# A change to a kernel

A Trainium2 kernel in raw Bass. Each change is traced through the code before it is run; then its result is given, and at the end why.

## The inputs

From the reference program:

~~~python
D_MODEL = 1024
BATCH = 1
SEQ = 256
DEPTH = 2
SSD_EXPAND = 2
SSD_INNER = SSD_EXPAND * D_MODEL
SSD_HEAD_DIM = 64
SSD_HEADS = SSD_INNER // SSD_HEAD_DIM
SSD_GROUPS = 4
SSD_STATE = 128
SSD_CONV = 5
SSD_CHUNK = 128
SSD_CONV_CH = SSD_INNER + 2 * SSD_GROUPS * SSD_STATE
DIFF_HEAD_DIM = 64
DIFF_HEADS = D_MODEL // (2 * DIFF_HEAD_DIM)
DIFF_WIDTH = DIFF_HEADS * 2 * DIFF_HEAD_DIM
Q_BLOCK = 128
ROPE_THETA = 10000.0
MEM_TOKENS = 256
CROSS_HEADS = 4
CROSS_HEAD_DIM = D_MODEL // CROSS_HEADS
CROSS_WIDTH = CROSS_HEADS * CROSS_HEAD_DIM
N_BRANCH = 3
IN_COLS = (SSD_INNER + SSD_CONV_CH + 2 * SSD_HEADS + 4 * DIFF_WIDTH
           + 2 * CROSS_WIDTH + N_BRANCH * D_MODEL)
DEEPNORM_ALPHA = (2 * DEPTH) ** 0.25
DEEPNORM_BETA = (8 * DEPTH) ** -0.25
NORM_EPS = 1e-5
N_META = 16
CONV_GROUPS = 8
CONV_GROUP_DIM = 64
D_CONV = CONV_GROUPS * CONV_GROUP_DIM
CONV_WIDTH = 3
MLA_HEADS = 8
QK_NOPE = 64
QK_ROPE = 32
V_HEAD = 64
Q_LORA = 256
KV_LORA = 128
NEG_INF = -1e30
def setup_inputs(seed=0):
    out = dict(first_inputs(seed))
    for name, value in second_inputs(seed + 1).items():
        if name != "x":
            out[name + "_2"] = value
    return out
def setup_inputs(seed=0):
    import zlib
    import numpy as np
    out = dict(_drawn_inputs(seed))
    spreads = {}
    factors = {'mem': 6.403,
     'conv_b': 8.0,
     'd_skip': 8.0,
     'ssd_norm_w': 8.0,
     'diff_lam': 8.0,
     'diff_norm_w': 8.0,
     'w_mem_kv': 6.037,
     'w_br_cross': 6.103,
     'gate_b': 8.0,
     'ln_g': 3.697,
     'ln_b': 3.611,
     'mix_b_gate_2': 8.0,
     'q_norm_g_2': 8.0,
     'kv_norm_g_2': 8.0}
    for name, (base, spread) in spreads.items():
        noise = np.random.default_rng([zlib.crc32(name.encode()), seed]).standard_normal(out[name].shape)
        drawn = base * np.exp(spread * noise) if base else spread * noise
        out[name] = __import__('jax').numpy.asarray(drawn.astype(out[name].dtype))
    for name, factor in factors.items():
        out[name] = (out[name] * factor).astype(out[name].dtype)
    return out
~~~

## The kernel

This version passes the check below. Parts that the changes do not touch are left out, as marked.

~~~python
import math
from contextlib import ExitStack
import concourse.bass as bass
from concourse import mybir
import numpy as np
F32 = mybir.dt.float32
F32R = mybir.dt.float32r
I32 = mybir.dt.int32
ACT = mybir.ActivationFunctionType
ALU = mybir.AluOpType
AXX = mybir.AxisListType.X
ds = bass.ds
P = 128
D = 1024
KT = D // P
# ... lines 16 to 18 left out
TOK2 = META + SEQ
TOK_TILES = [(0, 128), (128, 128), (256, 16)]
SSD_INNER, SSD_HEADS, GROUPS, HEADS_PER_GROUP = 2048, 32, 4, 8
# ... lines 22 to 45 left out
PB_CONVB, PB_NORM, PB_GATE, PB_LNG, PB_LNB, PB_DNW = 0, 24, 40, 64, 72, 80
PB_ROWS = 81
PA_ROWS = CONV_TAPS * CONV_TILES
PC_LNG, PC_LNB, PC_GATE, PC_CONV, PC_QN, PC_KVN = 0, 24, 48, 64, 76, 78
PC_ROWS = 79
K_ID = 0
K_MU = K_ID + P
K_ML = K_MU + 2 * P
K_ONES = K_ML + 2 * P
K_MEAN = K_ONES + P
K_ROT2 = K_MEAN + P
K_COS2 = K_ROT2 + QD
K_SIN2 = K_COS2 + TOK2
K_CAUS = K_SIN2 + TOK2
K_CAUS2 = K_CAUS + 3 * P
K_INV = K_CAUS2 + TOK2
K_EPS = K_INV + 1
K_SIGN = K_EPS + 3
K_SUB = K_SIGN + 1
K_COLS = K_SUB + P
EARLY_LOADS, LATE_LOADS = 7, 13
RAW = 2
# ... lines 68 to 74 stand in the diff
A_Q, B_Q, C_Q, D_Q = 0, 16, 32, 40
A_H, B_H, C_H, D_H = 0, 32, 64, 76
BASE2_Q, BASE2_H = DEPTH * L1_Q, SETUP_H + DEPTH * L1_H
L2_Q, L2_H = 46, 92
DN_Q = 11
M1_Q, M3_Q, M4_Q, M5_Q, F2_Q = 17, 21, 25, 27, 29
M1_H, M3_H, M4_H, M5_H, F2_H = 26, 34, 54, 62, 66
SCRATCH = 10368
UNITS1, UNITS_A, TURNS = 2 * L1_Q, 32, 30
# ... lines 84 to 98 left out
def constants():
    c = np.zeros((P, K_COLS), np.float32)
    r, q = np.arange(P)[:, None], np.arange(P)[None, :]
    c[:, K_ID:K_ID + P] = r == q
# ... lines 103 to 105 left out
    c[:, K_MEAN:K_MEAN + P] = 1.0 / D
    c[:, K_SUB:K_SUB + P] = 1.0 / (SUB * P)
    c[:, K_EPS], c[:, K_EPS + 1], c[:, K_EPS + 2] = 4 * NORM_EPS, 16 * NORM_EPS, NORM_EPS
    def rot(first, width, n):
        m = np.zeros((n, n), np.float32)
        h = width // 2
        for s in range(first, n, width):
# ... lines 113 to 122 left out
        at = NOPE + h * (ROPE // 2)
# ... lines 124 to 132 left out
def build(nc, a):
    ctx = ExitStack()
    with ctx:
# ... lines 136 to 145 left out
        const = sb("const", [P, K_COLS])
        xT = sb("xT", [P, KT, TOK2])
# ... lines 148 to 178 left out
        ps = [ctx.enter_context(nc.psum_tensor(f"ps{i}", [P, 512], F32)) for i in range(8)]
        def view(buf, at, n, w):
            return buf[:, at:at + n * w].rearrange("p (n w) -> p n w", w=w)
        ident = const[:, K_ID:K_ID + P]
        ones = const[:, K_ONES:K_ONES + P]
        mu, ml = const[:, K_MU:K_MU + 2 * P], const[:, K_ML:K_ML + 2 * P]
# ... lines 185 to 256 left out
        squares = cut(KT, TOK2)
        x_sum, off_sum, sq_sum = cut(2, TOK2), cut(1, TOK2)[:, 0, :], cut(2, TOK2)
        off2, rstd, rstd_in = cut(1, TOK2)[:, 0, :], cut(1, TOK2)[:, 0, :], cut(1, TOK2)[:, 0, :]
# ... lines 260 to 279 left out
        hi_ready = sem("weights_hi_ready")
        lo_ready = sem("weights_lo_ready")
        gd = sem("tile_done")
        gf = [sem(f"bank_free{i}") for i in range(2)]
        out_done = sem("out_done")
        params_in = sem("params_in")
        names = ("idle_ready skip_ready mem_turned mem_ready x_turned xT_ready rows_turned rows_free late_turned late_free dt_hi_ready dt_lo_ready x_hi_ready mem_hi_ready rope_ready x_ready dt_done dt_pre dt_exp a_ready row_done row_hi row_ready cum_ready sel_ready rows_cleared first_tap conv_acc "
                 "conv_tanh conv_ready xs_turned xdt_ready cb_done bc_done expo_ready decay_ready w_ready y_done "
                 "y_gated y_squared sq_added ssq_done ssd_sum ssd_rs ssd_ready "
# ... lines 289 to 295 stand in the diff
        S = {n: sem(n) for n in names.split()}
        block = ctx.enter_context(nc.Block())
        def rows(w):
            return w.rearrange("l (k p) c -> l p k c", p=P)
        W = {n: rows(a[n]) for n in ("w_in", "w_mem_kv", "w_br_ssd", "w_br_diff", "w_br_cross", "w_out",
                                     "ffn1_w_up_2", "ffn1_w_down_2", "ffn2_w_up_2", "ffn2_w_down_2", "mix_w_in_2", "w_uq_2",
                                     "w_ukv_2", "w_br_conv_2", "w_br_mla_2", "w_o_2")}
        def wcols(name, l, k0, nk, c, n):
            return W[name][ds(l, 1), :, k0:k0 + nk, ds(c, n)].rearrange("l p k c -> p (l k) c")
        @block.sync
        def _(sp):
            def const_cols(c, n, s):
                sp.dma_start(const[:, c:c + n], a["constants"][:, c:c + n]).then_inc(s, 16)
            def load(s, dst, src):
                sp.dma_start(dst, src).then_inc(s, 16)
            def spread(src):
                return src.unsqueeze(0).to_broadcast([P, src.shape[0]])
            const_cols(K_ID, P, ident_in)
            load(pos_in, pos_i, spread(a["positions"][0]))
            const_cols(K_INV, 5, pos_in)
            for src, dst, s in ((a["mem"][0], mem_tok, mem_in), (a["x"][0], x_tok, x_in)):
                for h in range(2):
                    c = slice(h * (D // 2), (h + 1) * (D // 2))
# ... lines 319 to 358 left out
            for l in range(DEPTH):
                L = l * L1_Q
                for g in range(GROUPS):
# ... lines 362 to 368 left out
                    if g == 0:
                        if l == 0:
                            sp.wait_ge(S["mem_ready"], 4)
                        else:
                            sp.wait_ge(S["merged_ready"], l * 4)
# ... lines 374 to 432 left out
        def _(pool):
            def add_bias(NL, n):
                pool.wait_ge(S["bias_ready"], NL + 1)
                pool.wait_ge(S["x_ready"], NL * KT + KT + KT)
                for o in range(KT):
                    x = xT[:, o, TOK2 - n:TOK2]
                    m = pool.tensor_tensor(x, x, norm_bias[:, o:o + 1].to_broadcast([P, n]), ALU.add)
                m.then_inc(S["x_full"], 1)
# ... lines 441 to 464 left out
        def _(pe):
            mm = pe.matmul
            def bank(T, k):
                pe.wait_ge(gf[k % 2], T + k // 2 + 1)
            def tile(T, k, out, pairs):
                bank(T, k)
# ... lines 471 to 478 left out
            def passes(out, s, j, x, xj, first, last):
                wh, wl, xh, xl = w_hi[:, s, j, :], w_lo[:, s, j, :], x[0][:, xj, :], x[1][:, xj, :]
                mm(out, wh, xh, start=first, stop=False)
                mm(out, wh, xl, start=False, stop=False)
                return mm(out, wl, xh, start=False, stop=last)
            def proj(Q, T, k, p, x, n=SEQ, j0=0, nk=KT, own=None):
                if own is None:
                    bank(T, k)
# ... lines 487 to 495 left out
            def first_three(Q, T, x, ready, n):
                for o in range(2):
                    bank(T, o)
# ... lines 499 to 506 left out
                        mm(out, w_lo[:, o, j, :], x[0][:, j, :], start=False, stop=False)
                    pe.wait_ge(S["x_ready"], ready + j + 1)
                    for o, out in enumerate(outs):
                        m = mm(out, w_hi[:, o, j, :], x[1][:, j, :], start=False, stop=(j == KT - 1))
                        if j == KT - 1:
                            m.then_inc(gd, 1)
            def mean_tiles(NL, n):
                pe.wait_ge(S["x_summed"], NL + 1)
                mm(ps[2][:, 0:n], const[:, K_SUB:K_SUB + P], x_sum[:, 0, 0:n], start=True, stop=True).then_inc(S["mean_done"], 1)
# ... lines 516 to 534 stand in the diff
            def last_sums(T, NL, n):
                off_part(T, 6, n)
                square_part(NL, 6, n)
# ... lines 538 to 543 stand in the diff
            def turn_tokens(tok, banks, arrived, turned):
                for b in range(4):
                    if b % 2 == 0:
                        pe.wait_ge(arrived[b // 2], 16)
                    for f in range(2 * b, 2 * b + 2):
                        for t in range(2):
                            m = pe.transpose(banks[b][:, (f % 2) * SEQ + t * P:(f % 2) * SEQ + (t + 1) * P],
                                             tok[:, t, f * P:(f + 1) * P], ident)
                    m.then_inc(S[turned], 1)
# ... lines 553 to 561 left out
            def turn_rows():
                pe.wait_ge(rows_in, 16 * EARLY_LOADS)
                at = 0
                for rows_x, n in ((rows_a, PA_ROWS), (rows_b, PB_ROWS)):
                    for l in range(DEPTH):
                        m = pe.transpose(ps[5][:, at:at + n], rows_x[0:n, l, :], const[0:n, K_ID:K_ID + n])
                        at += n
                m.then_inc(S["rows_turned"], 1)
            def turn_late():
                pe.wait_ge(late_rows_in, 16 * 7)
                for l in range(DEPTH):
                    pe.transpose(ps[4][:, l * PC_ROWS:(l + 1) * PC_ROWS], rows_c[0:PC_ROWS, l, :], const[0:PC_ROWS, K_ID:K_ID + PC_ROWS])
                for f in range(KT):
                    m = pe.transpose(ps[4][:, SEQ + f * META:SEQ + (f + 1) * META], meta_tok[0:META, 0, f * P:(f + 1) * P],
                                     const[0:META, K_ID:K_ID + META])
                m.then_inc(S["late_turned"], 1)
            def first_tile():
                bank(0, 0)
# ... lines 580 to 593 left out
            for l in range(DEPTH):
                L, LH = l * L1_Q, l * L1_H + SETUP_H
                def dt_tiles():
                    pe.wait_ge(S["dt_lo_ready"], l + 1)
                    for t in range(2):
                        out = ps[2 + t][:, 0:64]
                        for j in range(KT):
                            xh, xl = [x[:, j, META + t * P:META + (t + 1) * P] for x in (x_hi, x_lo)]
                            wh, wl = [w[:, ds(l, 1), j, :].rearrange("p a c -> p (a c)") for w in (w_dt_hi, w_dt_lo)]
# ... lines 603 to 606 left out
                def cumulate():
                    pe.wait_ge(S["a_ready"], l + 1)
                    for d, t, parts in ((0, 0, ((tri_le, 0),)), (0, 1, ((ones, 0), (tri_le, 1))),
                                        (1, 1, ((tri_ge, 1),)), (1, 0, ((ones, 1), (tri_ge, 0)))):
                        c = slice(d * SSD_HEADS, (d + 1) * SSD_HEADS)
# ... lines 612 to 614 left out
                    fwd, bwd = slice(0, SSD_HEADS), slice(SSD_HEADS, 2 * SSD_HEADS)
# ... lines 616 to 764 left out
                with pe.Fori(0, 4) as i:
                    Q, T = L + i * 2 + C_Q, LH + i * 3 + C_H
                    for u in range(2):
                        for o in range(2):
# ... lines 769 to 771 left out
                            for j in range(KT):
                                if j % 4 == 0:
                                    pe.wait_ge(S["y_split"], l * 8 + (2 * u + j // 4 + 1))
                                m = passes(ps[o][:, 0:SEQ], 2 * u + o, j, y1, KT * u + j, u + j == 0, u == 1 and j == KT - 1)
                            m.then_inc(gd if u else S["branch_part"], 1)
                    for b in (2, 3):
                        for o in range(2):
                            bank(T, 2 * b - 2 + o)
                            split(Q, 2 * b + o)
                            for j in range(KT):
                                if o == 0 and j % 4 == 0:
                                    pe.wait_ge(S["y_split"], l * 8 + (2 * b + j // 4 + 1))
                                m = passes(ps[o][:, 0:SEQ], (2 * b + o) % PARTS, j, y1, KT * b + j, j == 0, j == KT - 1)
                            m.then_inc(gd, 1)
                def project_out(Q, T, NL, x, n, merged, other_bank=0, heads=2):
                    pe.wait_ge(S["merged_ready"], merged + 3)
# ... lines 788 to 794 left out
                    pe.wait_ge(S["merged_ready"], merged + 4)
# ... lines 796 to 831 left out
            for l in range(DEPTH):
# ... lines 833 to 844 left out
                mm(ps[4][0:QD, 0:TOK2], const[0:QD, K_ROT2:K_ROT2 + QD], kr_raw[0:QD, :], start=True,
# ... lines 846 to 848 left out
                with pe.Fori(0, 4) as i:
# ... lines 850 to 877 left out
                    for h in range(2):
# ... lines 879 to 883 left out
                        for kt, at, n in ((0, 2 * P, P), (1, TOK2 + P, P), (2, 2 * TOK2 - P, META)):
                            m = pe.transpose(b[0:n, at:at + META], p_h2[0:META, h, kt * P:kt * P + n], const[0:META, K_ID:K_ID + META])
# ... lines 886 to 889 left out
                    for h in range(2):
                        r, c = slice(h * VH, (h + 1) * VH), slice(h * VH, (h + 1) * VH)
                        mm(ps[2][r, 0:TOK2], v2_tok[:, 0, c], pT[:, h, 0:TOK2], start=True, stop=False, skip_group_check=True)
                        mm(ps[2][r, P:TOK2], v2_tok[:, 1, c], pT[:, h, TOK2:2 * TOK2 - P], start=False, stop=False,
                           skip_group_check=True)
                        m = mm(ps[2][r, 2 * P:TOK2], v2_tok[0:META, 2, c], pT[0:META, h, 2 * TOK2 - P:2 * TOK2 - P + META],
                               start=False, stop=True, skip_group_check=True)
                    m.then_inc(S["pv2_done"], 1)
                for i in range(2):
                    Q, T = L + i + M4_Q, LH + i * 4 + M4_H
                    pe.wait_ge(S["mla_ready"], l * 4 + 4)
                    for k in range(8):
                        p, b = 2 * (k // 4) + k % 2, k // 2 % 2
                        if i == 0 and k < 2:
                            bank(T, k)
# ... lines 905 to 911 left out
            for j in range(KT):
                pe.wait_ge(S["x_out"], j + 1)
                for t in range(2):
                    m = pe.transpose(out_bank[2 * (j // 4) + t][:, j % 4 * P:(j % 4 + 1) * P], xT[:, j, META + t * P:META + (t + 1) * P], ident)
# ... lines 916 to 918 left out
        def _(act):
            def fn(out, in_, f, **kw):
                return act.activation(out, in_, f, **kw)
            def copy(out, in_, scale=1.0):
                return act.activation(out, in_, ACT.Copy, scale=scale)
            def done(T, k):
# ... lines 925 to 934 left out
            def split_after(Q, T, k, p):
                done(T, k)
                split(Q, p)
            def root_table():
                fn(stats[:, 56:57], const[:, K_ONES:K_ONES + 1], ACT.Sqrt)
            def first_squares(NL, b_col, params, n):
                copy(norm_bias[:, :], params[:, ds(b_col, KT)]).then_inc(S["bias_ready"], 1)
                c = slice(TOK2 - n, TOK2)
                for h in range(2):
                    act.wait_ge(S["centred"], NL * 2 + h + 1)
                    t = slice(2 * h, 2 * h + 2)
                    fn(squares[:, t, 0:n], xT[:, t, c], ACT.Square).then_inc(S["sq_ready"], 1)
            def square(T, o, n):
                act.wait_ge(gf[o % 2], T + o // 2 + 2)
# ... lines 949 to 958 stand in the diff
                for o in range(KT):
                    act.wait_ge(S["ln_scaled"], NL * KT + o + 1)
                    fn(x_hi[:, o, c], xT[:, o, c], ACT.Identity, bias=norm_bias[:, o:o + 1]).then_inc(S["x_hi_ready"], 1)
            taps, pb_, pc_ = [t[:, :, :].rearrange("p l n -> p (l n)") for t in (pa_all, pb_all, pc_all)]
            def pair(bank):
                return bank[:, :].rearrange("p (f s) -> p f s", f=2)
            for b in range(4):
                act.wait_ge(S["mem_turned"], b + 1)
                copy(mem_hi[:, 2 * b:2 * b + 2, :], pair(mem_banks[b])).then_inc(S["mem_hi_ready"], 1)
            act.wait_ge(S["angles_ready"], 1)
            fn(sinT[:, :], red[:, 0, :], ACT.Sin, scale=const[:, K_SIGN:K_SIGN + 1])
            fn(cosT[:, :], red[:, 1, :], ACT.Sin).then_inc(S["rope_ready"], 1)
# ... lines 971 to 990 left out
            def small_params():
                act.wait_ge(params_in, 16 * 4)
                fn(neg_a[:, :, :], neg_a[:, :, :], ACT.Exp).then_inc(S["nega_exp"], 1)
                copy(head_sel[2 * SSD_HEADS:P, :], const[2 * SSD_HEADS:P, K_ID:K_ID + SSD_HEADS])
                for r in (0, SSD_HEADS):
                    m = copy(head_sel[r:r + SSD_HEADS, :], const[r:r + SSD_HEADS, K_ID + r:K_ID + r + SSD_HEADS])
                m.then_inc(S["sel_ready"], 1)
                act.wait_ge(S["lam_dot"], 1)
                fn(stats[:, 4:8], stats[:, 0:4], ACT.Exp).then_inc(S["lam_exp"], 1)
            def x_copy(b):
                act.wait_ge(S["x_ready"], KT)
                copy(xT[:, 2 * b:2 * b + 2, META:TOK2], pair(x_banks[b])).then_inc(S["xT_ready"], 1)
            def late_copies():
# ... lines 1004 to 1007 left out
                copy(xT[:, :, 0:META], meta)
# ... lines 1009 to 1012 left out
            for l in range(DEPTH):
                L, LH = l * L1_Q, l * L1_H + SETUP_H
                turned_layers = l + 1
                for g in range(GROUPS):
                    Q, T, G = L + g * 4 + A_Q, LH + g * 8 + A_H, l * GROUPS + g
                    def conv_tanh(j):
# ... lines 1019 to 1021 left out
                        fn(xbc_t[:, j % 2, :], xbc[:, j, :], ACT.Tanh).then_inc(S["conv_tanh"], 1)
                    zeros = view(const, K_CAUS2, 6, 2)
                    copy(conv_in[:, :, 0:2], zeros)
                    copy(conv_in[:, :, 2 + SEQ:4 + SEQ], zeros)
                    for j in range(6):
                        done(T, j)
                        bank = {2: ps[6], 3: ps[5]}.get(j, ps[j % 2]) if g == 0 else ps[j % 2]
                        copy(conv_in[:, j, 2:2 + SEQ], bank[:, 0:SEQ]).then_inc(gf[j % 2], 1)
                        act.drain()
                        first = g * 4 + j if j < 4 else g + 16 + 4 * (j - 4)
                        fn(xbc[:, j, :], conv_in[:, j, 0:SEQ], ACT.Identity, scale=taps[:, ds(l * PA_ROWS + first, 1)],
                           bias=pb_[:, ds(l * PB_ROWS + first + PB_CONVB, 1)]).then_inc(S["first_tap"], 1)
# ... lines 1034 to 1043 left out
                        if g == 0 and j == 2:
                            act.wait_ge(S["dt_pre"], l + 1)
                            fn(dt_x[:, 2, :], dt_x[:, 1, :], ACT.Exp).then_inc(S["dt_exp"], 1)
                    def z_tile(j):
                        done(T, 6 + j)
# ... lines 1049 to 1051 left out
                        fn((z_t if j < 2 else xbc_t)[:, j % 2, :], ps[j % 2][:, 0:SEQ], ACT.Tanh, scale=0.5).then_inc(gf[j % 2], 1)
# ... lines 1053 to 1064 left out
                    cuts = ((0, 0, slice(0, 256), slice(0, 256)), (0, 1, slice(256, 384), slice(128, 256)),
                            (1, 0, slice(384, 512), slice(256, 384)), (1, 1, slice(512, 768), slice(256, 512)))
                    def decays(j):
# ... lines 1068 to 1075 left out
                        fn(decay[:, j % 4, :], expo[:, j % 2, :], ACT.Exp, scale=-1.0).then_inc(S["decay_ready"], 1)
                    def gate(j):
                        done(T, 10 + j)
                        fn(gate1[:, ds(g * 6 + j, 1), :].rearrange("p a s -> p (a s)"), ps[j % 2][:, 0:SEQ], ACT.Tanh, scale=0.5,
                           bias=pb_[:, ds(l * PB_ROWS + g * 6 + (PB_GATE + j), 1)]).then_inc(gf[j % 2], 1)
                        split(Q, 10 + j + 4)
                    def square_y(p):
# ... lines 1083 to 1085 left out
                        fn(y_sq[:, p % 2, :], y_ssd[:, g * 4 + p, :], ACT.Square).then_inc(S["y_squared"], 1)
# ... lines 1087 to 1101 left out
                def y_first(c):
                    copy(y_hi[:, 4 * c:4 * c + 4, :], y_all[:, 4 * c:4 * c + 4, :]).then_inc(S["y_hi_ready"], 1)
                for i in range(4):
# ... lines 1105 to 1128 left out
                    def exps(h):
                        for c in range(2):
                            b = 2 * h + c
                            act.wait_ge(S["s_max"], N * 4 + b + 1)
                            for t in range(2):
                                m = fn(prob[b][:, t, :], ps[2 + b][:, t * SEQ:(t + 1) * SEQ], ACT.Exp,
                                       bias=stats[:, 2 * b + t:2 * b + t + 1], accum_out=stats[:, 8 + 2 * b + t:9 + 2 * b + t])
# ... lines 1136 to 1157 left out
                    for e in range(2):
                        done(T, 12 + e)
                        fn(dg[:, e, :], ps[e][:, 0:SEQ], ACT.Tanh, scale=0.5).then_inc(S["dg_tanh"], 1)
# ... lines 1161 to 1167 left out
                    fn(cg_t[:, 0, :], ps[0][:, 0:SEQ], ACT.Tanh, scale=0.5).then_inc(S["cg_tanh"], 1)
                    split(Q, 18)
                    act.wait_ge(S["pv_done"], N + 1)
                    fn(o_sq, ps[2][:, :], ACT.Square).then_inc(S["o_squared"], 1)
# ... lines 1172 to 1176 left out
                    fn(cg_t[:, 1, :], ps[1][:, 0:SEQ], ACT.Tanh, scale=0.5).then_inc(S["cg_tanh"], 1)
# ... lines 1178 to 1183 left out
                    fn(o_rs, o_rs2, ACT.Sqrt).then_inc(S["o_rsq"], 1)
                    if i == 0:
                        fn(rs_ssd[:, 1, :], rs_ssd[:, 0, :], ACT.Sqrt, scale=1.0 / SSD_INNER,
                           bias=const[:, K_EPS + 2:K_EPS + 3]).then_inc(S["ssd_rs"], 1)
                for i in range(4):
                    Q, T = L + i * 2 + C_Q, LH + i * 3 + C_H
                    for o in range(2):
                        act.wait_ge(S["branch_part"], l * 8 + i * 2 + (o + 1))
# ... lines 1192 to 1199 left out
                    act.wait_ge(S["merged_sum"], l * 4 + i + 1)
                    copy(x_hi[:, ds(i * 2, 2), META:TOK2], m_sum).then_inc(S["merged_hi"], 1)
# ... lines 1202 to 1211 left out
            def feed_forward(f, Q, T, NL, b_col, size, final=False):
                def hidden_hi(i, j):
                    act.wait_ge(gf[j], T + i * 2 + 3)
                    copy(h_hi[:, ds(i * 2 + j, 1), 0:size].rearrange("p a s -> p (a s)"), ff_h[:, j, 0:size]).then_inc(S["h_hi_ready"], 1)
                for j in range(2):
                    done(T, j)
                    fn(ff_t[:, j, 0:size], ps[j][:, 0:size], ACT.Tanh, scale=0.5).then_inc(S["ff_tanh"], 1)
# ... lines 1219 to 1224 left out
                with act.Fori(1, FT // 2) as i:
                    for j in range(2):
                        done(T + i * 2, j)
                        fn(ff_t[:, j, 0:size], ps[j][:, 0:size], ACT.Tanh, scale=0.5).then_inc(S["ff_tanh"], 1)
# ... lines 1229 to 1249 left out
            for l in range(DEPTH):
# ... lines 1251 to 1254 left out
                def evac(T, k, out, scale=1.0, m=P, bank=None):
                    done(T, k)
                    copy(out, (bank or ps[k % 2])[0:m, 0:TOK2], scale).then_inc(gf[k % 2], 1)
# ... lines 1258 to 1262 left out
                fn(lat_sq, lat_raw, ACT.Square).then_inc(S["lat_squared"], 1)
# ... lines 1264 to 1269 left out
                fn(lat_rs[:, 0:2, :], lat_rs[:, 0:2, :], ACT.Sqrt).then_inc(S["lrs_ready"], 1)
# ... lines 1271 to 1275 left out
                for i in range(4):
                    Q, T, N = L + i + M3_Q, LH + i * 5 + M3_H, l * 4 + i
                    def gate(j):
                        done(T, 6 + j)
                        fn(gate2[:, i * 4 + j, 0:size], ps[j % 2][:, 0:size], ACT.Tanh, scale=0.5,
                           bias=pc_[:, ds(row + i * 4 + (PC_GATE + j), 1)]).then_inc(gf[j % 2], 1)
# ... lines 1282 to 1315 left out
                    copy(y2_hi[:, ds(i + 4, 1), :].rearrange("p a s -> p (a s)"), ps[2][:, 0:TOK2]).then_inc(S["mla_hi"], 1)
                    split(Q, 7)
                for q in range(4):
# ... lines 1319 to 1321 left out
                    act.wait_ge(S["merged_sum"], l * 4 + q + (4 * DEPTH + 1))
                    copy(x_hi[:, 2 * q:2 * q + 2, TOK2 - size:TOK2], m_sum2[:, :, 0:size]).then_inc(S["merged_hi"], 1)
# ... lines 1324 to 1337 left out
            for o in range(KT):
                act.wait_ge(S["ln_scaled"], (4 * DEPTH - 1) * KT + o + 1)
                fn(xT[:, o, META:TOK2], xT[:, o, META:TOK2], ACT.Identity, bias=norm_bias[:, o:o + 1]).then_inc(S["x_out"], 1)
# ... lines 1341 to 1343 left out
        def _(v):
            tt, ts, stt = v.tensor_tensor, v.tensor_scalar, v.scalar_tensor_tensor
            taps, pb_, pc_ = [t[:, :, :].rearrange("p l n -> p (l n)") for t in (pa_all, pb_all, pc_all)]
            def done(T, k):
# ... lines 1348 to 1354 left out
            def wide(x, n):
                return x.unsqueeze(1).to_broadcast([x.shape[0], n, x.shape[1]])
            def split(Q, p):
                v.wait_ge(hi_ready, 4 * Q + p + 1)
                tt(w_lo[:, p % PARTS, :, :], raw_at(slot_of(Q, p))[:, :, (p % 2) * P:(p % 2 + 1) * P], wh_f[:, p % PARTS, :, :],
                   ALU.subtract).then_inc(lo_ready, 1)
# ... lines 1361 to 1367 left out
            ts(an, red[:, 2, :], const[:, K_INV:K_INV + 1], None, ALU.mult)
# ... lines 1369 to 1372 left out
            for c in (C1, C2, C3):
                v.drain()
                stt(an, red[:, 3, :], -c, an, ALU.mult, ALU.add)
# ... lines 1376 to 1379 left out
            stt(red[:, 1, :], an, math.pi / 2, red[:, 2, :], ALU.add, ALU.add)
            v.drain()
            ts(red[:, 1, :], red[:, 1, :], PI_DOWN, -PI_DOWN, ALU.min, ALU.max).then_inc(S["angles_ready"], 1)
            def pair(bank):
                return bank[:, :].rearrange("p (f s) -> p f s", f=2)
            for b in range(4):
                v.wait_ge(S["mem_hi_ready"], b + 1)
                t = slice(2 * b, 2 * b + 2)
                tt(mem_lo[:, t, :], pair(mem_banks[b]), mem_hi[:, t, :].bitcast(F32), ALU.subtract).then_inc(S["mem_ready"], 1)
            def x_rest(b):
                v.wait_ge(S["x_hi_ready"], 2 * b + 2)
                t = slice(2 * b, 2 * b + 2)
                tt(x_lo[:, t, META:TOK2], pair(x_banks[b]), xh_f[:, t, META:TOK2], ALU.subtract).then_inc(S["x_ready"], 2)
            for b in range(4):
                x_rest(b)
            v.sem_inc(S["x_full"], 1)
            for p in range(PARTS):
                split(0, p)
            def dt_weights(l):
                v.wait_ge(S["dt_hi_ready"], l + 1)
                tt(w_dt_lo[:, l, :, :], w_dt[:, l, :, :], w_dt_hi[:, l, :, :].bitcast(F32), ALU.subtract).then_inc(S["dt_lo_ready"], 1)
# ... lines 1401 to 1406 left out
            def lam_factors():
# ... lines 1408 to 1412 left out
                for l in range(DEPTH):
                    tt(lam[:, l, 0:1], lam[:, l, 2:3], stats[:, 4 + 2 * l:5 + 2 * l], ALU.subtract)
            def meta_rest():
                v.wait_ge(S["late_free"], 1)
                tt(x_lo[:, :, 0:META], xT[:, :, 0:META], xh_f[:, :, 0:META], ALU.subtract)
            dt_weights(0)
            lam_products()
            def sum_tile(T, NL, o, scale, n, third=None):
                if o == 0:
                    v.wait_ge(S["x_full"], NL + 1)
                done(T, o)
                c, p = slice(TOK2 - n, TOK2), (third if third and o == 2 else ps[o % 2])[:, 0:n]
                if o < SUB:
                    stt(xT[:, o, c], xT[:, o, c], scale, p, ALU.mult, ALU.add).then_inc(gf[o % 2], 1)
                else:
                    tt(xT[:, o, c], xT[:, o, c], p, ALU.add).then_inc(gf[o % 2], 1)
            def sum_first(NL, n):
                c = slice(TOK2 - n, TOK2)
                v.drain()
                tt(x_sum[:, :, 0:n], xT[:, 0:2, c], xT[:, 2:4, c], ALU.add)
                v.drain()
                tt(x_sum[:, 0, 0:n], x_sum[:, 0, 0:n], x_sum[:, 1, 0:n], ALU.add).then_inc(S["x_summed"], 1)
            def centre(NL, scale, n):
                c = slice(TOK2 - n, TOK2)
                v.wait_ge(S["mean_done"], NL + 1)
                t = xT[:, SUB:KT, c]
                stt(t, t, scale, wide(ps[2][:, 0:n], KT - SUB), ALU.mult, ALU.subtract)
                for h in range(2):
                    t = xT[:, 2 * h:2 * h + 2, c]
                    tt(t, t, wide(ps[2][:, 0:n], 2), ALU.subtract).then_inc(S["centred"], 1)
                v.drain()
            def sum_squares(NL, n):
                c = slice(TOK2 - n, TOK2)
                v.drain()
                tt(off_sum[:, 0:n], xT[:, 4, c], xT[:, 5, c], ALU.add).then_inc(S["off_summed"], 1)
                v.wait_ge(S["sq_ready"], NL * 6 + 2)
                tt(sq_sum[:, :, 0:n], squares[:, 0:2, 0:n], squares[:, 2:4, 0:n], ALU.add)
                v.drain()
                v.wait_ge(S["sq_ready"], NL * 6 + 4)
                tt(sq_sum[:, :, 0:n], sq_sum[:, :, 0:n], squares[:, 4:6, 0:n], ALU.add)
                v.drain()
# ... lines 1454 to 1479 stand in the diff
                    v.drain()
                    for o in range(4, KT):
# ... lines 1482 to 1501 stand in the diff
                last_split()
            v.wait_ge(tabs_in, 32)
            for l in range(DEPTH):
                L, LH = l * L1_Q, l * L1_H + SETUP_H
                def dt_exponent():
                    bias_l = flat(dt_bias[:, ds(l, 1), :])
                    for t in range(2):
                        v.wait_ge(S["dt_done"], l * 2 + t + 1)
                        tt(dt_x[:, 0, t * 64:(t + 1) * 64], ps[2 + t][:, 0:64], bias_l, ALU.add)
                    v.drain()
                    stt(dt_x[:, 1, :], dt_x[:, 0, :], -1.0, dt_x[:, 0, :], ALU.mult, ALU.min).then_inc(S["dt_pre"], 1)
                def dt_softplus():
                    nega_l = flat(neg_a[:, ds(l, 1), :])
# ... lines 1515 to 1521 left out
                    v.reciprocal(dt_x[:, 3, :], dt_x[:, 3, :])
# ... lines 1523 to 1528 left out
                    for c in (15, 13, 11, 9, 7, 5, 3):
                        v.drain()
                        stt(p_, p_, 1.0 / c, s2, ALU.add, ALU.mult)
                    v.drain()
                    stt(p_, p_, 1.0, s, ALU.add, ALU.mult)
                    ts(dt_x[:, 7, :], dt_x[:, 0, :], 0.0, None, ALU.max)
                    v.drain()
                    stt(flat(dt_tok[:, :, :]), p_, 2.0, dt_x[:, 7, :], ALU.mult, ALU.add)
# ... lines 1537 to 1540 left out
                for g in range(GROUPS):
                    Q, T, G = L + g * 4 + A_Q, LH + g * 8 + A_H, l * GROUPS + g
                    def conv(j):
                        first = g * 4 + j if j < 4 else g + 16 + 4 * (j - 4)
                        v.wait_ge(S["first_tap"], G * 6 + j + 1)
                        c = xbc[:, j, :]
                        tap = lambda n: taps[:, ds(l * PA_ROWS + first + n * CONV_TILES, 1)]
                        for n in range(1, CONV_TAPS):
                            if n > 1:
                                v.drain()
                            m = stt(c, conv_in[:, j, n:n + SEQ], tap(n), c, ALU.mult, ALU.add)
                        m.then_inc(S["conv_acc"], 1)
                    def conv_silu(j):
                        v.wait_ge(S["conv_tanh"], G * 6 + j + 1)
                        stt(xbc[:, j, :], xbc_t[:, j % 2, :], 1.0, xbc[:, j, :], ALU.add, ALU.mult).then_inc(S["conv_ready"], 1)
                    def z_silu_tile(j):
                        read(T, 6 + j)
                        stt(z_silu[:, j, :], (z_t if j < 2 else xbc_t)[:, j % 2, :], 1.0, z_silu[:, j, :], ALU.add, ALU.mult)
# ... lines 1559 to 1571 left out
                    if g == 0:
                        v.wait_ge(S["row_hi"], l + 1)
                        tt(cum_rows[SSD_HEADS:2 * SSD_HEADS, :], ps[3][0:SSD_HEADS, :], cum_rows[0:SSD_HEADS, :].bitcast(F32),
                           ALU.subtract).then_inc(S["row_ready"], 1)
                    for t in range(2):
                        v.wait_ge(S["xs_turned"], G * 2 + t + 1)
                        for d in range(2):
                            first = d * SSD_HEADS + g * HEADS_PER_GROUP
                            dt_wide = dt_tok[:, t, first:first + HEADS_PER_GROUP].unsqueeze(2).to_broadcast([P, HEADS_PER_GROUP, 64])
# ... lines 1581 to 1592 left out
                    def gate_y(p):
                        v.drain()
                        v.wait_ge(S["y_done"], G * 8 + 2 * p + 2)
                        stt(y_tmp, xbc[:, p, :], skip.rearrange("p l t -> p (l t)")[:, ds(l * 16 + (g * 4 + p), 1)],
                            ps[4 + 2 * (p % 2)][:, 0:SEQ], ALU.mult, ALU.add)
                        v.drain()
                        stt(flat(y_ssd[:, ds(g * 4 + p, 1), :]), y_tmp, 0.5, z_silu[:, p, :], ALU.mult,
# ... lines 1600 to 1620 left out
                def y_rest(c):
                    v.wait_ge(S["y_hi_ready"], l * 8 + c + 1)
                    t = slice(4 * c, 4 * c + 4)
                    tt(y_lo[:, t, :], y_all[:, t, :], y_hi[:, t, :].bitcast(F32), ALU.subtract).then_inc(S["y_split"], 1)
# ... lines 1625 to 1627 left out
                for i in range(4):
# ... lines 1629 to 1671 left out
                    def silu_gate(k, e, t_buf, out, ready):
                        v.wait_ge(S[ready], N * 2 + e + 1)
                        stt(out[:, e, :], t_buf[:, e, :], 1.0, ps[k % 2][:, 0:SEQ], ALU.add, ALU.mult).then_inc(gf[k % 2], 1)
# ... lines 1675 to 1698 left out
                    v.reciprocal(o_rs2, o_n).then_inc(S["o_var"], 1)
# ... lines 1700 to 1708 left out
                    stt(flat(y_cross[:, ds(i * 2, 2), :]), ps[4][:, :], 0.5, flat(cg_s), ALU.mult, ALU.mult).then_inc(S["cross_ready"], 1)
# ... lines 1710 to 1713 left out
                for i in range(4):
# ... lines 1715 to 1732 left out
                    tt(m_sum, part[:, 0:2, :], part[:, 4:6, :], ALU.add).then_inc(S["merged_sum"], 1)
                    v.drain()
                    v.wait_ge(S["merged_hi"], l * 4 + i + 1)
                    tt(x_lo[:, ds(i * 2, 2), META:TOK2], m_sum, xh_f[:, ds(i * 2, 2), META:TOK2], ALU.subtract).then_inc(S["merged_ready"], 1)
# ... lines 1737 to 1747 left out
            def feed_forward(f, Q, T, NL, g_col, b_col, size, final=False):
                def gated(i, j):
                    v.wait_ge(S["ff_tanh"], f * FT + i * 2 + j + 1)
                    stt(ff_g[:, j, 0:size], ff_t[:, j, 0:size], 1.0, ps[j][:, 0:size], ALU.add, ALU.mult).then_inc(gf[j], 1)
# ... lines 1752 to 1754 left out
                def hidden_lo(i, j):
                    v.wait_ge(S["h_hi_ready"], f * FT + i * 2 + j + 1)
                    tt(flat(h_lo[:, ds(i * 2 + j, 1), 0:size]), ff_h[:, j, 0:size], flat(hh_f[:, ds(i * 2 + j, 1), 0:size]),
                       ALU.subtract).then_inc(S["h_ready"], 1)
# ... lines 1759 to 1793 left out
            for l in range(DEPTH):
# ... lines 1795 to 1804 left out
                v.reciprocal(lat_rs[:, 0:2, :], lat_rs[:, 0:2, :]).then_inc(S["lvar_ready"], 1)
# ... lines 1806 to 1842 left out
                for i in range(4):
# ... lines 1844 to 1876 left out
                    tt(flat(y2_lo[:, ds(i + 4, 1), :]), ps[2][:, 0:TOK2], flat(mla_f[:, ds(i, 1), :]), ALU.subtract).then_inc(S["mla_ready"], 1)
                    split(Q, 7)
                def merged_rest(q):
                    t = slice(2 * q, 2 * q + 2)
                    v.wait_ge(S["merged_hi"], l * 4 + q + (4 * DEPTH + 1))
                    c = slice(TOK2 - size, TOK2)
                    tt(x_lo[:, t, c], m_sum2[:, :, 0:size], xh_f[:, t, c], ALU.subtract).then_inc(S["merged_ready"], 1)
                for q in range(4):
# ... lines 1885 to 1896 left out
                    tt(m_sum2[:, :, 0:size], part2[:, 0:2, 0:size], part2[:, 2:4, 0:size], ALU.add).then_inc(S["merged_sum"], 1)
# ... lines 1898 to 1934 left out
~~~

## The check

Each version is built for the chip and then run in the instruction-level simulator with its race detector on. The run must end, and the outputs must be finite and agree with the reference within bounds. A version can fail by a data race, a semaphore race, a deadlock, NaN or inf, wrong values, a read of memory that it has not written, or a refusal by the build. The simulator fills memory that was never written with NaN and refuses most reads of bytes that still belong to an earlier tile.

## Change 1, to the kernel above

~~~diff
--- before.py
+++ after.py
@@ -68,7 +68,7 @@
 PARTS = 4
 UNIT_INC = 32
 LO_CREDIT = 3
-WARM = 30
+WARM, WARM_SPREAD = 12, 10
 WARM_MEM, WARM_X, WARM_W = 4, 4, 8
 SETUP_H = 0
 L1_Q, L1_H = 42, 80
@@ -289,7 +289,7 @@
                  "qk_ready s_done s_max p_ready mix_ready mix_turned mixT_ready pv_done o_squared osum_done "
                  "o_var o_rsq att_ready dg_tanh cg_tanh cs_done cs_max cp_ready cn_ready "
                  "cturned cT_ready cpv_done cross_ready "
-                 "y_hi_ready y_split branch_part merged_sum merged_hi merged_ready mean_done centred x_summed off_summed sq_summed sq_ready off_done off_squared var_done var_ready rstd_ready ln_scaled bias_ready x_full "
+                 "y_hi_ready y_split branch_part merged_sum merged_hi merged_ready mean_done centred x_summed off_summed sq_summed sq_ready off_done off_rows_done off_squared var_done var_ready rstd_ready rstd_made rstd_spread ln_scaled bias_ready x_full "
                  "ff_tanh h_hi_ready h_ready down_part mla_weights conv2_made mla_hi lat_squared lsum_done lvar_ready lrs_ready lat_ready "
                  "krot_done kr_ready q_ready s2_done s2_masked s2_max "
                  "lam_dot lam_exp nega_exp angles_ready p2_ready p2_norm p2_turned p2T_ready pv2_done mla_ready x_out out_turned out_copied_act out_copied_dve")
@@ -516,19 +516,26 @@
             def off_first(NL, n):
                 pe.wait_ge(S["off_summed"], NL + 1)
                 mm(ps[4][:, 0:n], const[:, K_MEAN:K_MEAN + P], off_sum[:, 0:n], start=True, stop=False)
+                quarter_sums(2, off_sum[:, 0:n], n, True, False)
+            def quarter_sums(bank, x, n, first, last, done=None):
+                q = n // 4
+                for g in range(4):
+                    m = mm(ps[bank][32 * g:32 * (g + 1), 0:q], const[:, K_MEAN:K_MEAN + 32], x[:, g * q:(g + 1) * q],
+                           start=first, stop=last, skip_group_check=True)
+                    if last:
+                        m.then_inc(S[done], 1)
             def square_first(NL, n):
                 pe.wait_ge(S["sq_summed"], NL + 1)
-                mm(ps[3][:, 0:n], const[:, K_MEAN:K_MEAN + P], sq_sum[:, 0, 0:n], start=True, stop=False)
+                quarter_sums(3, sq_sum[:, 0, 0:n], n, True, False)
             def off_part(T, o, n):
                 read(T, o)
+                quarter_sums(2, xT[:, o, TOK2 - n:TOK2], n, False, o == KT - 1, "off_rows_done")
                 m = mm(ps[4][:, 0:n], const[:, K_MEAN:K_MEAN + P], xT[:, o, TOK2 - n:TOK2], start=False, stop=(o == KT - 1))
                 if o == KT - 1:
                     m.then_inc(S["off_done"], 1)
             def square_part(NL, o, n):
                 pe.wait_ge(S["sq_ready"], NL * 6 + o - 1)
-                m = mm(ps[3][:, 0:n], const[:, K_MEAN:K_MEAN + P], squares[:, o, 0:n], start=False, stop=(o == KT - 1))
-                if o == KT - 1:
-                    m.then_inc(S["var_done"], 1)
+                quarter_sums(3, squares[:, o, 0:n], n, False, o == KT - 1, "var_done")
             def keep_warm(count):
                 for j in range(count):
                     mm(ps[7][:, 0:SEQ], mem_hi[:, j % KT, 0:P], mem_hi[:, j % KT, :], start=True, stop=True)
@@ -538,6 +545,12 @@
                 off_part(T, 7, n)
                 square_part(NL, 7, n)
                 keep_warm(WARM)
+                pe.wait_ge(S["rstd_made"], NL + 1)
+                q = n // 4
+                for g in range(4):
+                    mm(ps[2][:, g * q:(g + 1) * q], const[:, K_ID + 32 * g:K_ID + 32 * g + 1].to_broadcast([P, P]), rstd[:, 0:q],
+                       start=True, stop=True).then_inc(S["rstd_spread"], 1)
+                keep_warm(WARM_SPREAD)
             def idle_products(out, count):
                 for j in range(count):
                     mm(out[:, 0:SEQ], idle[:, 0:P], idle, start=True, stop=True)
@@ -949,10 +962,11 @@
                 fn(squares[:, o, 0:n], xT[:, o, TOK2 - n:TOK2], ACT.Square).then_inc(S["sq_ready"], 1)
             def layer_norm(NL, eps, n, last_split, final=False):
                 c = slice(TOK2 - n, TOK2)
-                act.wait_ge(S["off_done"], NL + 1)
-                fn(off2[:, 0:n], ps[4][:, 0:n], ACT.Square).then_inc(S["off_squared"], 1)
+                q = n // 4
+                act.wait_ge(S["off_rows_done"], 4 * (NL + 1))
+                fn(off2[:, 0:q], ps[2][:, 0:q], ACT.Square).then_inc(S["off_squared"], 1)
                 act.wait_ge(S["var_ready"], NL + 1)
-                fn(rstd_in[:, 0:n], rstd[:, 0:n], ACT.Sqrt, bias=const[:, K_EPS + eps:K_EPS + eps + 1]).then_inc(S["rstd_ready"], 1)
+                fn(rstd_in[:, 0:q], rstd[:, 0:q], ACT.Sqrt, bias=const[:, K_EPS + eps:K_EPS + eps + 1]).then_inc(S["rstd_ready"], 1)
                 if final:
                     return
                 last_split()
@@ -1454,26 +1468,32 @@
                 tt(sq_sum[:, 0, 0:n], sq_sum[:, 0, 0:n], sq_sum[:, 1, 0:n], ALU.add).then_inc(S["sq_summed"], 1)
             def layer_norm(NL, g_col, b_col, params, n, last_split, final=False):
                 c = slice(TOK2 - n, TOK2)
-                def less_offset(o):
-                    t = xT[:, o:o + 2, c]
-                    tt(t, t, wide(ps[4][:, 0:n], 2), ALU.subtract)
+                q = n // 4
+                def less_offset(o, k=2):
+                    t = xT[:, o:o + k, c]
+                    tt(t, t, wide(ps[4][:, 0:n], k), ALU.subtract)
                 def scaled(o):
-                    stt(xT[:, o, c], xT[:, o, c], params[:, ds(g_col + o, 1)], rstd[:, 0:n], ALU.mult,
+                    stt(xT[:, o, c], xT[:, o, c], params[:, ds(g_col + o, 1)], ps[2][:, 0:n], ALU.mult,
                         ALU.mult).then_inc(S["ln_scaled"], 1)
                 def lower(o):
                     v.wait_ge(S["x_hi_ready"], NL * KT + KT + o + 1)
                     stt(x_lo[:, o, c], xT[:, o, c], params[:, ds(b_col + o, 1)], xh_f[:, o, c], ALU.add,
                         ALU.subtract).then_inc(S["x_ready"], 1)
                 v.wait_ge(S["off_squared"], NL + 1)
-                less_offset(0)
-                v.wait_ge(S["var_done"], NL + 1)
-                tt(rstd[:, 0:n], ps[3][:, 0:n], off2[:, 0:n], ALU.subtract).then_inc(S["var_ready"], 1)
-                less_offset(2)
+                v.wait_ge(S["var_done"], 4 * (NL + 1))
+                tt(rstd[:, 0:q], ps[3][:, 0:q], off2[:, 0:q], ALU.subtract).then_inc(S["var_ready"], 1)
+                v.wait_ge(S["off_done"], NL + 1)
+                less_offset(0, 1)
                 v.wait_ge(S["rstd_ready"], NL + 1)
-                v.reciprocal(rstd[:, 0:n], rstd_in[:, 0:n])
+                v.reciprocal(rstd[:, 0:q], rstd_in[:, 0:q]).then_inc(S["rstd_made"], 1)
+                less_offset(1, 1)
                 v.drain()
+                v.wait_ge(S["rstd_spread"], 4 * (NL + 1))
                 if final:
-                    for o in range(4):
+                    scaled(0)
+                    less_offset(2)
+                    v.drain()
+                    for o in range(1, 4):
                         scaled(o)
                     less_offset(4)
                     less_offset(6)
@@ -1482,20 +1502,21 @@
                         scaled(o)
                     return
                 scaled(0)
+                less_offset(2)
                 scaled(1)
+                lower(0)
+                lower(1)
+                scaled(2)
                 less_offset(4)
-                lower(0)
-                scaled(2)
-                lower(1)
                 scaled(3)
                 lower(2)
+                lower(3)
+                scaled(4)
                 less_offset(6)
-                scaled(4)
-                lower(3)
                 scaled(5)
                 lower(4)
+                lower(5)
                 scaled(6)
-                lower(5)
                 scaled(7)
                 lower(6)
                 lower(7)
~~~

### Trace

1. Hunks in order.
 - Constants: `WARM` goes from 30 to 12, and `WARM_SPREAD = 10` is new.
 - Names: `off_rows_done`, `rstd_made` and `rstd_spread` are added.
 - PE sums: `quarter_sums` is new. It puts offset sums in ps[2] and square sums in ps[3], 32 partitions per quarter of the tokens. ps[4] keeps the full-width offset. `var_done` now rises by 4.
 - PE `last_sums`: it waits on `rstd_made`, writes four matmuls to ps[2], and adds warm matmuls on ps[7].
 - ACT `layer_norm`: works on width q = n // 4 and reads ps[2].
 - DVE `layer_norm`: `rstd` has width q, `scaled` reads ps[2], `less_offset` takes k, and the order is new.

2. Shapes. n is SEQ = 256 or TOK2 = 272, so q is 64 or 68 and both divide exactly. For g = 0 the output is `ps[bank][0:32, 0:q]` and x columns 0:q. For g = 2 it is partitions 64:96 and columns 2q:3q. For g = 3 it is partitions 96:128 and columns 3q:4q. The stationary `const[:, K_MEAN:K_MEAN + 32]` is 128 by 32, all 1/D. Each quarter therefore holds its tokens' mean, copied on 32 partitions. The Trainium skill's TensorE page allows column tiles at 0/32/64/96, so the outputs are legal.

3. Do four `start=True` matmuls in one bank wipe one another's sums? The PSUM page says on trn2 the clearing covers the bank times the quadrants written. Each matmul writes exactly one quadrant, so the four groups stay independent. Later calls use start=False: ps[2] gets `off_sum` (tiles 4+5), then tile 6, then tile 7. ps[3] gets `sq_sum` (tiles 0 to 5), then 6 and 7. The same terms as before are summed.

4. Is ps[2] still being read as the mean when `off_first` starts it? PE waits `off_summed` NL+1. That increment is on the DVE add of xT tiles 4 and 5 in `sum_squares`, behind a drain. `centre`, which reads `ps[2][:, 0:n]`, scales tiles 4..7 before their projections are added and ends in `v.drain()`. The mean readers are finished, so neither overwrite nor bank collision arises there.

5. Counts. In `off_part`, o = 6 has last False and gives no increment; o = 7 gives four on `off_rows_done`. ACT waits 4(NL+1): 4 at NL=0, 16 at NL=3, 32 at NL=7. `var_done` matches the same way. `off_done` stays at one, on the ps[4] matmul that follows. `rstd_spread` rises four per norm and DVE waits 4(NL+1). `rstd_made` is one per norm. Each semaphore has a single producing engine, so no foreign increment can satisfy a wait.

6. Deadlock? ACT needs `off_rows_done`, which PE issues before `square_part(7)`. DVE needs `off_squared` and `var_done`, then gives `var_ready`. ACT gives `rstd_ready` before its `last_split`. DVE waits `off_done` (already issued by PE) and `rstd_ready`, then gives `rstd_made`. PE gives `rstd_spread`; only then does DVE block on it. The chain has no return edge.

7. The spread matmul. The stationary is `const[:, K_ID + 32 * g:...+1].to_broadcast([P, P])`, so entry [p, m] is 1 only for p = 32g. Output[m, j] = rstd[32g, j], which is token g*q + j, stored at column g*q + j. All partitions of `rstd[:, 0:q]` are written by `v.reciprocal`, so no unwritten NaN meets a zero weight. The step of 0 lies in the free dimension, not in dim 0. Each start clears bits but not the data of earlier columns, as the PSUM page states, so the four slices coexist.

8. Overwriting ps[2] by the spread: ACT's Square read of ps[2] finished at `off_squared`, which DVE awaited before `rstd_made`. DVE reads ps[3] only after the fourth `var_done`, while PE's warm matmuls sit in ps[7]. No collision in either.

9. `rstd` and its partners. The subtract writes rstd, ACT reads it after `var_ready`, and DVE rewrites it after `rstd_ready`. PE reads after `rstd_made`. The next norm's write comes after the `rstd_spread` wait. off2 is held by the `var_ready` wait that ACT has passed in this norm, and rstd_in by the one in the following norm. `off_sum` and `sq_sum` are read by PE until `off_done` and `var_done`, both awaited. `less_offset(6)` writes xT tiles that PE read in `off_part`, and `off_done` covers that.

10. DVE same-engine reads, since the VectorE page warns that following an op is not a fence. `less_offset(0, 1)` and `(1, 1)` are followed by `v.drain()` before `scaled(0)` and `scaled(1)`. `less_offset(2)` is followed by `scaled(1)`, `lower(0)`, `lower(1)`, then `scaled(2)`. `lower(1)` waits `x_hi_ready` for tile 1, which follows `ln_scaled` from `scaled(1)`, an instruction later than `less_offset(2)` on a strict FIFO. For `less_offset(4)`: `scaled(3)`, then `lower(3)` waits on tile 3, then `scaled(4)`. For `less_offset(6)`: `scaled(5)`, `lower(5)`, then `scaled(6)`. In the final branch a drain follows `less_offset(2)`, and the retained drain precedes `scaled(4)`. Each producer is covered.

11. Operands. `scaled` takes xT from SBUF, a scalar pointer, and one PSUM tensor, ps[2]; one PSUM tensor is the stated limit. `less_offset` likewise has only ps[4]. ACT reads PSUM legally. `params` and xT addresses are unchanged.

12. ps[2] now lives until `scaled(7)`; formerly it was free after `centre`. Which PE write to ps[2] comes next? After a non-final norm, `first_three` runs per j with `pe.wait_ge(S["x_ready"], ready + j + 1)`; its last trip needs `lower(7)`, which needs `scaled(7)`. Anything queued after it, such as `dt_tiles` writing ps[2 + t], is behind the last read. The calls of `first_three` are in left-out lines, as is its `outs`; its use of `bank(T, o)` for o = 0, 1 fits ps[0] and ps[1].

13. After the final norm PE transposes tile j once `x_out` is j+1. Tile 0 can be transposed while DVE still runs `scaled(1..7)` on ps[2]. Would `out_bank` include ps[2]? Its definition is left out. Up to the last `less_offset(6)`, ps[4] was already being read beside the early transposes, so the banks had to avoid a live one; whether ps[2] was used is not shown and no fault is concluded from it.

14. ps[7] warm matmuls: count and place only; `mem_hi` is read as before, and no printed reader of ps[7] is moved. The shorter `WARM` only alters time.

15. Weighing. Arithmetic, counts, drains and bank clearing all close on printed lines. The riskiest access is `scaled` reading ps[2] to the end of the norm: its write is closed by `v.wait_ge(S["rstd_spread"], 4 * (NL + 1))`, and its later overwrite by the `x_ready` waits in `first_three`. The remaining doubt is the unseen `out_bank`, which would give a data race. The forecast is a pass.

Verdict before the run: it passes the check (chance of passing: 73 in 100).

### Result

The version passed the check. It also gave the right result on a Trainium2 chip.

## Why change 1 passed

A near version failed with a data race:

~~~text
PsumBankConflict: PSUM bank conflict (core 0): PE WRITE(ps2) and the earlier PE WRITE(ps2) both use PSUM bank 2, partitions 0-31, and nothing orders them: the earlier instruction is PE instruction #4526 and engine PE is only synchronized with PE instructions through #4513. PSUM collision: two Tensor Engine matmuls from different row tiles (stationary operands at SBUF partitions 0 and 32, tiling mode 32x128) write the same PSUM bank quadrant (partitions 0-127 and 0-127) without ordering. The PE array runs different row tiles of one tiling mode concurrently; on trn2 this is NRT error 1004 (PSUM_COLLISION) at 4 or more fp32 columns per matmul and silently wrong sums at 1-2 columns.
[cut]
~~~

From that version to this one:

~~~diff
--- before.py
+++ after.py
@@ -549,6 +549,5 @@
                 q = n // 4
                 for g in range(4):
-                    r = slice(32 * g, 32 * (g + 1))
-                    mm(ps[2][:, g * q:(g + 1) * q], const[r, K_ID + 32 * g:K_ID + 32 * g + 1].to_broadcast([32, P]), rstd[r, 0:q],
+                    mm(ps[2][:, g * q:(g + 1) * q], const[:, K_ID + 32 * g:K_ID + 32 * g + 1].to_broadcast([P, P]), rstd[:, 0:q],
                        start=True, stop=True).then_inc(S["rstd_spread"], 1)
                 keep_warm(WARM_SPREAD)
@@ -1489,4 +1488,5 @@
                 v.reciprocal(rstd[:, 0:q], rstd_in[:, 0:q]).then_inc(S["rstd_made"], 1)
                 less_offset(1, 1)
+                v.drain()
                 v.wait_ge(S["rstd_spread"], 4 * (NL + 1))
                 if final:
@@ -1503,19 +1503,19 @@
                     return
                 scaled(0)
+                less_offset(2)
                 scaled(1)
-                less_offset(2)
                 lower(0)
+                lower(1)
                 scaled(2)
-                lower(1)
+                less_offset(4)
                 scaled(3)
-                less_offset(4)
                 lower(2)
+                lower(3)
+                scaled(4)
                 less_offset(6)
-                scaled(4)
-                lower(3)
                 scaled(5)
                 lower(4)
+                lower(5)
                 scaled(6)
-                lower(5)
                 scaled(7)
                 lower(6)
~~~

The easiest place to break is the spread in `last_sums`: four matmuls write disjoint column slices of `ps[2]`, on all 128 partitions, with nothing between them. PE queue order is enough only while they share a row tile. The line that keeps it right is `const[:, K_ID + 32 * g:K_ID + 32 * g + 1].to_broadcast([P, P]), rstd[:, 0:q]`. Every g contracts over all 128 partitions, and the one-hot column picks row 32g.

The near version sliced both operands with `r = slice(32 * g, 32 * (g + 1))`. Its matmuls therefore started at SBUF partitions 0, 32, 64 and 96, four row tiles writing one bank. The message reports stationary operands at partitions 0 and 32, "tiling mode 32x128", both writing bank 2: likely g = 0 and g = 1. Disjoint columns did not help, because the conflict is per bank and quadrant.

The rule is in the message and the PSUM page: different row tiles may not access one bank at the same time, and software must order them. The `quarter_sums` matmuls differ in another way: they are full-height with four column tiles on disjoint quadrants, which the same page allows.

The near version's missing `v.drain()` and other DVE order are not what its message names; whether they fail by themselves is not run. This version passed in the simulator and also gave the right result on the chip.

The trace in hindsight. Step 7 decided most: it read the stationary as full height with a 1 only at p = 32g, and so closed unwritten data, the partition step and bit clearing. It never asked whether the four writes to `ps[2]` share a row tile, the one hazard the near run shows; step 2 treated only column tiles. The outcome was right, but this reason is missing. Step 10 closed the DVE read-after-write order by printed lines.



Step 12 rested on the left-out `outs` and calls of `first_three`, and step 13 on the left-out `out_bank`. The clean run settles both for this version: no later PE write conflicts with the `scaled` reads of `ps[2]`.

To carry over. When several unordered matmuls write one PSUM bank and quadrant, check the start partition and height of their SBUF operands: different row tiles of one tiling mode collide even on disjoint columns, while full-height operands keep PE order.
